# A change to a kernel

A Trainium2 kernel in Tile. Each change is traced through the code before it is run; then its result is given, and at the end why.

## The inputs

From the reference program:

~~~python
D_MODEL = 1024
BATCH = 1
SEQ = 512
DEPTH = 2
N_A_LAYERS = DEPTH // 2
N_B_LAYERS = DEPTH - N_A_LAYERS
HEAD_DIM = 64
MIX_WIDTH = D_MODEL
MEM_HEADS = 4
MEM_WIDTH = MEM_HEADS * HEAD_DIM
MAIN_WIDTH = MIX_WIDTH - MEM_WIDTH
CHUNK = 128
A_GROUPS = 6
A_GROUP_DIM = MAIN_WIDTH // A_GROUPS
FOX_HEADS = MAIN_WIDTH // HEAD_DIM
Q_BLOCK = 128
N_MEM = 256
D_FF = -(-8 * D_MODEL // (3 * 256)) * 256
RMS_EPS = 1e-6
LN_EPS = 1e-5
FORGET_BIAS = 4.0
kernel_name = "yoco_gmlp_fox_memory_hybrid"
_drawn_inputs = setup_inputs
def setup_inputs(seed: int = 0) -> dict:
    key = jax.random.key(seed)
    ks = jax.random.split(key, 24)
    f32 = jnp.float32
    def dense(k, shape, fan_in):
        return jax.random.normal(k, shape, f32) * (fan_in ** -0.5)
    def gain(k, shape):
        return 1.0 + 0.05 * jax.random.normal(k, shape, f32)
    x = jax.random.normal(ks[0], (BATCH, SEQ, D_MODEL), f32)
    mem = jax.random.normal(ks[1], (BATCH, N_MEM, D_MODEL), f32)
    w_shared_kv = jnp.concatenate([
        dense(ks[19], (D_MODEL, 2 * MAIN_WIDTH), D_MODEL),
        0.1 * dense(ks[20], (D_MODEL, FOX_HEADS), D_MODEL)], axis=-1)
    return {
        'x': x,
        'mem': mem,
        'ln_mix_pre': gain(ks[2], (DEPTH, D_MODEL)),
        'ln_mix_post': gain(ks[3], (DEPTH, D_MODEL)),
        'ln_ffn_pre': gain(ks[4], (DEPTH, D_MODEL)),
        'ln_ffn_post': gain(ks[5], (DEPTH, D_MODEL)),
        'ln_mem': gain(ks[6], (DEPTH, D_MODEL)),
        'w_mem_kv': dense(ks[7], (DEPTH, D_MODEL, 2 * MEM_WIDTH), D_MODEL),
        'w_out': dense(ks[8], (DEPTH, MIX_WIDTH, D_MODEL), MIX_WIDTH),
        'w_ffn_gate': dense(ks[9], (DEPTH, D_MODEL, D_FF), D_MODEL),
        'w_ffn_up': dense(ks[10], (DEPTH, D_MODEL, D_FF), D_MODEL),
        'w_ffn_down': dense(ks[11], (DEPTH, D_FF, D_MODEL), D_FF),
        'w_in_a': dense(ks[12], (N_A_LAYERS, D_MODEL, 2 * MAIN_WIDTH + MEM_WIDTH), D_MODEL),
        'w_spatial': dense(ks[13], (N_A_LAYERS, A_GROUPS, CHUNK, CHUNK), CHUNK),
        'b_spatial': 1.0 + 0.05 * jax.random.normal(ks[14], (N_A_LAYERS, A_GROUPS, CHUNK), f32),
        'ln_v_g': gain(ks[15], (N_A_LAYERS, MAIN_WIDTH)),
        'ln_v_b': 0.02 * jax.random.normal(ks[16], (N_A_LAYERS, MAIN_WIDTH), f32),
        'ln_shared': gain(ks[17], (D_MODEL,)),
        'w_shared_kv': w_shared_kv,
        'b_forget': FORGET_BIAS + 0.1 * jax.random.normal(ks[18], (FOX_HEADS,), f32),
        'w_in_b': dense(ks[21], (N_B_LAYERS, D_MODEL, MAIN_WIDTH + MEM_WIDTH), D_MODEL),
    }
def setup_inputs(seed=0):
    import zlib
    import numpy as np
    out = dict(_drawn_inputs(seed))
    spreads = {}
    factors = {'ln_mem': 5.18,
     'ln_v_b': 5.969,
     'b_forget': 28.472,
     'b_spatial': 2.788,
     'ln_v_g': 4.021,
     'ln_shared': 8.0}
    for name, (base, spread) in spreads.items():
        noise = np.random.default_rng([zlib.crc32(name.encode()), seed]).standard_normal(out[name].shape)
        drawn = base * np.exp(spread * noise) if base else spread * noise
        out[name] = jnp.asarray(drawn.astype(out[name].dtype))
    for name, factor in factors.items():
        out[name] = (out[name] * factor).astype(out[name].dtype)
    return out
~~~

## The kernel

This version passes the check below. Parts that the changes do not touch are left out, as marked.

~~~python
from contextlib import ExitStack, contextmanager
from itertools import cycle
import concourse.bass as bass
import concourse.tile as tile
from concourse import mybir
from concourse._compat import with_exitstack
F32 = mybir.dt.float32
F32R = mybir.dt.float32r
BF16 = mybir.dt.bfloat16
AF = mybir.ActivationFunctionType
ALU = mybir.AluOpType
AX = mybir.AxisListType
PSUM = bass.MemoryType.PSUM
P = 128
T = 512
D = 1024
KT = 8
TB = T // P
NMEM = 256
# ... lines 20 to 27 left out
WIDE = 256 + HEADS
# ... lines 29 to 33 left out
def hybrid(ctx: ExitStack, tc: tile.TileContext, i: dict, out: bass.AP):
# ... lines 35 to 38 left out
    tp = ctx.enter_context(tc.tile_pool(name="temps", bufs=4))
    wp = ctx.enter_context(tc.tile_pool(name="weights", bufs=4))
    sp = ctx.enter_context(tc.tile_pool(name="small", bufs=8))
    pp = ctx.enter_context(tc.tile_pool(name="psum", bufs=3, space=PSUM))
    hp = ctx.enter_context(tc.tile_pool(name="rows", bufs=1))
    dp = ctx.enter_context(tc.tile_pool(name="scratch", bufs=1, space=bass.MemoryType.DRAM))
    n_of = {}
    last_load, last_exp, last_split, last_hi, last_turn = ([None] for _ in range(5))
    def name(s):
        n_of[s] = n_of.get(s, 0) + 1
        return f"{s}_{n_of[s]}"
    def act(s, dt=F32R, shape=(P, T)):
        return ap.tile(list(shape), dt, tag="a", name=name(s))
# ... lines 52 to 65 left out
    for _ in range(9):
# ... lines 67 to 96 left out
    def pair_of_parts(n=512, aside=False):
        if aside:
            return act("whi"), act("wlo")
        return tuple(wp.tile([P, 2 * WIDE], F32R, tag=t, name=name("w" + t), bufs=8)[:, :n] for t in ("hi", "lo"))
    def cut(pair, w):
        return [(pair[0][:, d : d + w], pair[1][:, d : d + w]) for d in range(0, pair[0].shape[1], w)]
    def raw_tile():
        return wp.tile([P, 1024], F32, tag="raw", name=name("raw"), bufs=4)
    def loaded(src, raw=None):
        raw = raw_tile() if raw is None else raw
        load(raw, src)
        return raw
    def prepared(src, shape, eng=None):
        raw = wp.tile([P, 1024], F32, tag="raw", name=name("raw"), bufs=4)
        n = shape[0] * shape[1]
        dst = raw[:, :n].rearrange("p (a b) -> p a b", a=src.shape[1]) if len(src.shape) == 3 else raw[:, :n]
        load(dst, src)
        return weight_parts(raw, shape, eng)
    def weight_parts(raw, shape, eng=None):
        n = shape[0] * shape[1]
        parts = []
        for d in range(0, n, 512):
            pair = pair_of_parts(min(512, n - d))
            split(raw[:, d : min(d + 512, n)], *pair, eng)
            parts += cut(pair, shape[1])
        return parts
    two_sums, to_sum, credit, last_pow, last_scale = {}, [], [0, 0], [], []
    def load(dst, src):
        last_load[0] = nc.sync.dma_start(dst, src)
        credit[1] += credit[0]
        if credit[1] >= 1:
            credit[1] -= 1
            sums_ahead()
    def sums_ahead():
        if not to_sum:
            return
        w, layer, m = to_sum.pop(0)
        both = two_sums[w, layer, m] = dp.tile([P, 1040], F32, tag=name("sums"), name=name("sums"))[:, :1024]
        with behind(last_load[0]):
            if w == "w_out":
                four = both.rearrange("p (m k c) -> p m k c", m=4, k=2)
                c = slice(256 * m, 256 * m + 128)
                for dh in range(2):
                    nc.sync.dma_start(four[:, :, dh, :],
                                      i[w][layer, 4 * dh : 4 * dh + 4, :, c].rearrange("m p c -> p m c"))
                more = i[w][layer, 4:8, :, 256 * m : 256 * m + 256].rearrange("m p c -> p m c")
                G.dma_start(both.rearrange("p (m c) -> p m c", m=4), more, accum_op=ALU.add)
            elif w == "w_down":
                four = both.rearrange("p (m k c) -> p m k c", m=4, k=2)
                for dh in range(2):
                    nc.sync.dma_start(four[:, :, dh, :],
                                      i[w][layer, 4 * dh : 4 * dh + 4, :, m, :].rearrange("m p c -> p m c"))
                more = i[w][layer, 4:8, :, m : m + 2, :].rearrange("m p k c -> p m (k c)")
                with behind(*(last_pow if m == 2 else ())):
                    G.dma_start(both.rearrange("p (m c) -> p m c", m=4), more, accum_op=ALU.add)
            else:
# ... lines 153 to 171 stand in the diff
    def token_products(o, x, w, tb, start, stop):
        c = slice(tb * P, (tb + 1) * P)
        mm3(o.rearrange("p (m c) -> p m c", c=P), (x[0][:, c], x[1][:, c]), w, start, stop)
    def mm3(o, w, x, start, stop, more=False):
        PE.matmul(o, w[0], x[0], start=start, stop=False, skip_group_check=more)
        PE.matmul(o, w[0], x[1], start=False, stop=False, skip_group_check=more)
        return PE.matmul(o, w[1], x[0], start=False, stop=stop, skip_group_check=more)
    def group(ws, xs, cols, tags, nk=KT, what="ps", after={}, lag=0):
        c0, c1 = cols
        outs = [ps(t, (P, c1 - c0), s=what) for t in tags]
        def step(b, k):
            return mm3(outs[b], ws[b][k], (xs[k][0][:, c0:c1], xs[k][1][:, c0:c1]), k == 0, k == nk - 1)
        last = len(ws) - 1
        for k in range(nk):
            for b in range(last):
                end = step(b, k)
            for x in range(0 if k == lag else k, k + 1) if k >= lag else ():
                end = step(last, x)
            if k in after:
                with behind(end):
                    after[k]()
        return outs
    def queue(blocks):
        fs, loads = [], {}
        for load, some in blocks:
            loads.setdefault(max(len(fs) - 3, 0), []).append(load)
            fs += some
        def run(n):
            for f in (*loads.get(n, ()), fs[n]):
                f()
        return [lambda n=n: run(n) for n in range(len(fs))]
    def take(pieces, n):
        some = pieces[:n]
        del pieces[:n]
        return some
    @contextmanager
    def behind(*some):
        with ExitStack() as stack:
            for x in some:
                stack.enter_context(tc.issue_after(x.ins))
            yield
    def later(src_dst):
        with tc.issue_after(last_load[0].ins):
            for dst, src in src_dst:
                nc.sync.dma_start(dst, src)
    def split(src, hi, lo, eng=None):
        last_hi[0] = A.copy(hi, src)
        last_split[0] = last_hi[0], (eng or V).tensor_sub(lo, src, hi)
    def scaled_parts(src, g, hi, lo):
        last_hi[0] = A.activation(hi, src, AF.Copy, scale=g)
        return V.scalar_tensor_tensor(out=lo, in0=src, scalar=g, in1=hi, op0=ALU.mult, op1=ALU.subtract)
# ... lines 223 to 227 left out
    class Norm:
# ... lines 229 to 239 left out
        def finish(self, cols):
# ... lines 241 to 244 left out
            for tb in tbs:
                some = self.sums(tb, cols)
# ... lines 247 to 251 left out
        def sums(self, tb, cols):
# ... lines 253 to 260 left out
    class PairNorm(Norm):
# ... lines 262 to 273 left out
        def sums(self, tb, cols):
# ... lines 275 to 279 left out
    def normed_parts(block, k, cols, hi, lo):
        c0, c1 = cols
        return scaled_parts(h[:, k, c0:c1], gain(block, k), hi[:, c0:c1], lo[:, c0:c1])
    def parts(s):
        return [(act(f"{s}hi"), act(f"{s}lo")) for _ in range(KT)]
# ... lines 285 to 287 left out
    def load_mem():
        tiles = [plain("mem", (P, 2, NMEM)) for _ in range(KT // 2)]
        for k2, t in enumerate(tiles):
            nc.sync.dma_start(t, i["mem"][:, 2 * k2 : 2 * k2 + 2, :])
        return tiles
# ... lines 293 to 307 left out
    def mem_inputs(layer, memt):
        xs = []
        for k in range(KT):
            t = act("mparts", shape=(P, 2, NMEM))
            scaled_parts(memt[k // 2][:, k % 2, :], gain(G_MEM + layer, k), t[:, 0, :], t[:, 1, :])
            xs.append((t[:, 0, :], t[:, 1, :]))
        return xs
    def mem_project(layer, xs, wk):
        keys = []
        wv = [prepared(i["w_mem_v"][layer, kh], (4, 256)) for kh in range(2)]
        for m in range(2):
# ... lines 319 to 321 left out
            for j in range(2):
                own, other = rows(j)
                both = act("memk", shape=(P, 2, NMEM))
                A.copy(both[own, 0, :], kf[own, :])
                V.tensor_sub(both[own, 1, :], kf[own, :], both[own, 0, :])
                if layer:
                    G.dma_start(both[other, :, :].bitcast(F32), both[own, :, :].bitcast(F32))
                else:
                    A.copy(both[other, 0, :], kf[own, :])
                    V.tensor_sub(both[other, 1, :], kf[own, :], both[own, 0, :])
                keys.append(both)
        vals = []
        for mt in range(2):
# ... lines 335 to 341 left out
            vals.append(act("memv", shape=(P, MH, 2, 64)))
            split(vf.rearrange("p (a b) -> p a b", a=MH), vals[mt][:, :, 0, :], vals[mt][:, :, 1, :])
        return keys, vals
    def store(src, mixed, m):
        mixed[m] = act("mixedhi"), act("mixedlo")
        split(src, *mixed[m])
    joined = {}
    def join(o, mixed, m, j, whole=None):
        own, _ = rows(j)
# ... lines 351 to 357 left out
        if j:
            return (lambda: whole(m, joined[m])) if whole else lambda: split(joined[m], *mixed[m])
    class Softmax:
# ... lines 361 to 374 left out
        def turn(self, n, pieces):
            tr = ps("tr", s="tr")
            hi, lo = temp("pT", dt=F32R), temp("pT", dt=F32R)
# ... lines 378 to 380 left out
            split(tr[:, :w], hi[:, :w], lo[:, :w])
            last_turn[0] = last_hi[0]
            self.tr[n] = hi, lo
# ... lines 384 to 408 left out
    class FoxHead(Softmax):
# ... lines 410 to 414 left out
        def logits(self, tb):
            qa, qc, ka, kc = self.parts
# ... lines 417 to 447 left out
    def attend(heads, before={}, between={}):
# ... lines 449 to 451 left out
        for n, u in enumerate(list(heads) + [None]):
# ... lines 453 to 456 left out
            for what in steps:
# ... lines 458 to 463 left out
                elif what[0] in "SN":
                    if u:
                        (u.logits if what[0] == "S" else u.norm)(x)
                elif r and x in r.blocks:
                    rest = (r.transpose if what[0] == "T" else r.values)(x)
                    if rest:
                        late.append(rest)
# ... lines 471 to 474 left out
    def mem_heads(layer, q, mixed, whole=None):
        heads = [MemHead(layer, pr, j, q, mixed, whole) for pr in range(2) for j in range(2)]
        return heads
    def layer_a():
        a = parts("a")
        pre = Norm()
        wq, w0 = ([], []), []
        raws = [wp.tile([P, 1024], F32, tag="raw", name=name("raw"), bufs=4) for _ in range(4)]
        def some_weights(raw, src, half, parts, w):
            c = slice(512 * half, 512 * half + 512)
            last_load[0] = nc.sync.dma_start(raw[:, c], src[:, c])
            pair = pair_of_parts()
            split(raw[:, c], *pair)
            parts.extend(cut(pair, w))
        def first_rows():
            pair = pair_of_parts()
            w = raws[2][:, :512]
# ... lines 492 to 496 left out
            for k in range(2):
                hi, lo = (t[:, 256 * k : 256 * k + 256] for t in pair)
                with behind(*ends):
                    V.tensor_copy(hi, w[:, 256 * k : 256 * k + 256])
                    V.tensor_sub(lo, w[:, 256 * k : 256 * k + 256], hi)
                ends = [normed_parts(G_MIX_PRE, k, cols, *a[k]) for cols in ((FULL,) if k else HALVES)]
            w0.extend(cut(pair, 256))
        def query_weights(m, half):
            some_weights(raws[m], i["w_a_q"][m], half, wq[m], P)
        def first_value_weights(n):
            some_weights(raws[2 + n // 2], i["w_a_v"][0, n // 2], n % 2, w0, 256)
# ... lines 508 to 549 left out
        def value_block(j):
            w, o = [], []
            def load():
                for kh in range(2):
                    w.extend(prepared(i["w_a_v"][j, kh], (4, 256)))
            def piece(tk, kh):
                if kh == 0:
                    o.append(ps("mm", (P, 256), s="v"))
# ... lines 558 to 564 left out
            return load, [lambda tk=tk, kh=kh: piece(tk, kh) for tk in range(TB) for kh in range(2)]
        with tc.tile_pool(name="sgu", bufs=1) as lp:
# ... lines 567 to 584 left out
            qf = [plain("q") for _ in range(2)]
# ... lines 586 to 594 left out
            q = [(act("q"), act("q")) for _ in range(2)]
            for f, pair in zip(qf, q):
                stacked(f, FULL, pair)
            mem_kv.append(mem_project(0, xs, wk))
# ... lines 599 to 604 left out
            wsf = wp.tile([P, 1024], F32, tag="raw", name="wsf", bufs=4)
# ... lines 606 to 610 left out
            def spatial_parts():
                for g in range(0, NG, 2):
                    both = wp.tile([P, 2 * WIDE], F32R, tag="hi" if g else "lo", name=name("whi"), bufs=8)[:, :512] \
                        .rearrange("p (a b c) -> p a b c", a=2, b=2)
                    split(wsf[:, g * P : (g + 2) * P].rearrange("p (a c) -> p a c", a=2), both[:, :, 0, :], both[:, :, 1, :])
                    two_ws.append(both)
                    ws.extend(both[:, n] for n in range(2))
            def spatial_bias():
# ... lines 619 to 621 left out
                for n, both in enumerate(two_ws):
                    o = ps("lg", (P, 2, P), s="rows")
                    for part in range(2):
                        PE.matmul(o, tri[:, 384:], both[:, :, part, :], start=part == 0, stop=part == 1)
# ... lines 626 to 635 left out
            def gate_weights(n):
                while len(wu) < min(n, NG):
                    wu.append(prepared(i["w_a_u"][len(wu)], (KT, P)))
            def gate_piece(k):
                if k == 0:
                    gate_weights(1)
                    gate.append(ps("mm"))
                mm3(gate[0], wu[0][k], a[k], k == 0, k == KT - 1)
            def gate_inputs(m):
                gate_weights(m + 2)
                [o] = group([wu[m]], a, FULL, ["lg"]) if m else gate
                us.append(plain("u"))
# ... lines 648 to 650 left out
            to_sum.extend(("w_out", 0, q) for q in range(2))
            pairs = OutPairs(0)
            between[1].append(sums_ahead)
            between[2].append(sums_ahead)
            between[1].append(spatial_parts)
            between[3].append(spatial_bias)
            between[4] = [lambda k=k: gate_piece(k) for k in range(KT)]
            attend(mem_heads(0, q, mixed, pairs.whole), between=between)
# ... lines 659 to 670 left out
            def normed(j):
                for tp2 in range(2):
                    vt = vg[j, tp2]
                    for n in range(2):
                        tk = 2 * tp2 + n
                        if n:
                            A.activation(vt[:, n, :], vt[:, n, :], AF.Identity, bias=nb[:, tk : tk + 1],
                                         scale=rv[:, tk : tk + 1])
                        else:
                            V.tensor_scalar(out=vt[:, n, :], in0=vt[:, n, :], scalar1=mv[:, tk, 0:1],
                                            scalar2=rv[:, tk : tk + 1], op0=ALU.subtract, op1=ALU.mult)
                    hi, lo = act("vhi", shape=(P, 2, 256)), act("vlo", shape=(P, 2, 256))
                    split(vt, hi, lo)
                    vp[j, tp2] = (hi, lo)
            def spatial(g):
                t = temp("s", (P, TB, P))
                c = slice((g % 2) * P, (g % 2 + 1) * P)
                for tp2 in range(2):
                    o = ps("mm", (P, 2, 2, P), s="s")
                    hi, lo = vp[g // 2, tp2]
                    for n in range(2):
                        PE.matmul(o[:, n], hi[:, n, c], ws[g], start=True, stop=False)
                        PE.matmul(o[:, n, 1, :], lo[:, n, c], ws[g][:, 0, :], start=False, stop=True)
                    two = t[:, 2 * tp2 : 2 * tp2 + 2, :]
                    V.scalar_tensor_tensor(out=two, in0=o[:, :, 0, :], scalar=vcols[:, g : g + 1],
                                           in1=bsp[:, g, :].unsqueeze(1).to_broadcast([P, 2, P]),
                                           op0=ALU.mult, op1=ALU.add)
                    V.scalar_tensor_tensor(out=two, in0=o[:, :, 1, :], scalar=vcols[:, g : g + 1], in1=two,
                                           op0=ALU.mult, op1=ALU.add)
                t2 = temp("sgu")
                V.tensor_mul(t2, t.rearrange("p a b -> p (a b)"), us[g])
                if g < 2:
                    pairs.whole(g, t2)
                else:
                    store(t2, mixed, g)
            to_sum.extend(("w_gate", 0, 6 + 2 * j) for j in range(8))
            credit[0] = 0.5
            gate_inputs(0)
            stats()
            gate_inputs(1)
            normed(0)
            gate_inputs(2)
# ... lines 713 to 722 stand in the diff
            for g in range(3, NG):
                spatial(g)
                for f in take(more, 5 if g < NG - 1 else 4):
                    f()
        return mix_tail(0, mixed, pairs.ys)
    def tail_of(xs, load, ys, eps=None, last=False, turned_sign=False):
        ws, tail_split = {}, [None]
        nk = len(xs)
        ss, v, r = small("ss", 12), small("v"), small("r")
        def tail(tb, halfway=None, ahead=None):
            if not ws:
                for dh in range(2):
                    for kp in range(nk // 2):
                        ws[kp, dh] = load(kp, dh, dh == 1)
                tail_split[0] = last_split[0]
            c = slice(tb, tb + 1)
            final = last and tb == TB - 1
            two = small("two", 1) if final else None
            with_gain = [temp("yg") for _ in range(2)] if final else None
            at = [(0, 0, 4), (1, 0, 2), (1, 2, 4)] if final else [(0, 0, 4), (1, 0, 4)]
            for n, (dh, m0, m1) in enumerate(at):
                o = ps("lg" if dh and m0 == 0 else "mm", s="y")
                cols = slice(m0 * P, m1 * P)
                for k in range(nk):
                    w = [part[:, m0:m1, :] for part in ws[k // 2, dh][k % 2]]
                    token_products(o[:, cols], xs[k], w, tb, k == 0, k == nk - 1)
                y = ys[tb][dh][:, cols]
                (V.tensor_sub if turned_sign and dh else V.tensor_add)(y, o[:, cols], y)
                junk = temp("sq", (P, T), "sq", 3, BF16)
                one = ss[:, 3 * tb + n : 3 * tb + n + 1]
                if final and n == len(at) - 1:
                    V.tensor_tensor_reduce(out=junk[:, cols], in0=y, in1=y, scale=1.0 / D, scalar=two,
                                           op0=ALU.mult, op1=ALU.add, accum_out=v[:, c])
                    rows = ps("lg", s="rows")
                    for k in range(4):
                        PE.transpose(rows[:, k * P : (k + 1) * P], h[:, k, tb * P : (tb + 1) * P], ident)
                    o = ps("mm", s="idle")
                    for x in range(8):
                        PE.transpose(o[:, x % 4 * P : (x % 4 + 1) * P], ident, ident)
# ... lines 762 to 768 left out
                elif n == len(at) - 1:
# ... lines 770 to 783 left out
                return
            first = ahead() if ahead else ()
            def scale():
                with behind(*first):
                    for y in ys[tb]:
                        A.activation(y, y, AF.Copy, scale=r[:, c])
            if ahead:
                return scale
            scale()
        return tail, ys, tail_split
    def turned(ys, k, tbs, out):
        for n, tb in enumerate(tbs):
            PE.transpose(out[:, n * P : (n + 1) * P], ys[tb][k // 4][:, k % 4 * P : (k % 4 + 1) * P], ident)
    def residual(o, k, cols, post):
        c0, c1 = cols
        V.scalar_tensor_tensor(out=h[:, k, c0:c1], in0=o, scalar=gain(post, k), in1=h[:, k, c0:c1],
                               op0=ALU.mult, op1=ALU.add)
    def out_part(layer, mixed):
        ys = [[None] * 2 for _ in range(TB)]
        def block(dh):
            w, o = [], []
            def load():
                for kp in range(2):
                    w.extend(out_weights(layer, kp, dh))
            def piece(tb, n):
                if n == 0:
                    o.append(ps("mm", s="y"))
                for k in range(2 * n, 2 * n + 2):
                    token_products(o[tb], mixed[ORDER[k]], w[k], tb, k == 0, k == 3)
                if n == 1:
                    ys[tb][dh] = plain("y")
                    A.copy(ys[tb][dh], o[tb])
            return load, [lambda tb=tb, n=n: piece(tb, n) for tb in range(TB) for n in range(2)]
        return ys, [block(dh) for dh in range(2)]
    class OutPairs:
        ORDERED = (0, 2, 3, 1, 6, 5, 4)
        def __init__(self, layer):
            self.layer, self.waiting, self.pairs = layer, {}, []
            self.ys = [[None] * 2 for _ in range(TB)]
# ... lines 823 to 830 stand in the diff
            flat = lambda x: x.rearrange("p a b -> p (a b)")
            t = temp("tsum")
            one = act("mixedhi"), act("mixedlo")
            split(u1, *one)
            V.tensor_sub(t[:, left], u1[:, right], u0[:, right])
            V.tensor_sub(u0[:, right], u0[:, left], u0[:, right])
            V.scalar_tensor_tensor(out=t[:, right], in0=u0[:, right], scalar=-1.0, in1=u1[:, right],
                                   op0=ALU.mult, op1=ALU.subtract)
            zero = act("mixedhi"), act("mixedlo")
            split(u0, *zero)
            V.scalar_tensor_tensor(out=u1[:, left], in0=t[:, right], scalar=-1.0, in1=u1[:, left],
                                   op0=ALU.mult, op1=ALU.subtract)
            both, last = (flat(p()), flat(p())), p()
            split(t, *both)
            split(u1[:, left], last[:, 0], last[:, 1])
            half = lambda pair, c: tuple(x[:, c] for x in pair)
            self.pairs.append({0: half(zero, left), 6: half(zero, right), 2: half(one, left), 5: half(one, right),
                               1: half(both, left), 3: half(both, right), 4: (last[:, 0], last[:, 1])})
# ... lines 849 to 869 stand in the diff
                V.tensor_add(r["a11"], r["a21"], r["a11"])
            elif n == 5:
                V.tensor_add(r["a12"], r["a11"], r["a12"])
            src = r[{0: "a11", 1: "s3", 2: "a12", 3: "a11", 4: "a22", 5: "a12", 6: "a21"}[n]]
            w = pair_of_parts()
            split(src, *(x.rearrange("p (m c) -> p m c", c=P) for x in w))
            return w
        def product(self, n, q, w):
            bank = {0: "x", 3: "x", 6: "x", 5: "x", 2: "z", 1: "y", 4: "y"}[n]
            first = n in (0, 2, 1)
            if first and q == 0:
                self.o[bank] = [ps("tr" if bank == "x" else "lg", s="y") for _ in range(2)]
            for t in range(2):
                x = self.pairs[q][n]
                tokens = slice(t * P, (t + 1) * P)
                mm3(self.o[bank][t], tuple(part[:, tokens] for part in x), w, first and q == 0, False, True)
                if q:
                    self.tap(n, t, self.o[bank][t])
        def tap(self, n, t, o):
            ys = self.ys
            if n in (0, 3, 6):
                kept = self.o[n, t] = act("kept", F32)
                A.copy(kept, o)
            if n == 5:
                ys[2 + t][0] = plain("y")
                A.copy(ys[2 + t][0], o)
            elif n in (2, 4, 6):
                tb, dh = {2: (t, 0), 4: (t, 1), 6: (2 + t, 1)}[n]
                ys[tb][dh] = plain("y")
                V.tensor_add(ys[tb][dh], self.o["y"][t] if n == 6 else o, self.o[{2: 0, 4: 3, 6: 6}[n], t])
        def pieces(self):
            order = [(n, q) for n in self.ORDERED for q in range(2)]
            ready = {}
            def begin():
                for x in range(3):
                    ready[x] = self.weights(*order[x])
            def run(x):
                if x + 3 < len(order):
                    ready[x + 3] = self.weights(*order[x + 3])
                self.product(*order[x], ready.pop(x))
            return begin, [lambda x=x: run(x) for x in range(len(order))]
    def mix_tail(layer, mixed, ys):
# ... lines 912 to 918 stand in the diff
        h0, h1 = HALVES
        xs = {} if scaled is not None else parts("xs")
        def turn(half, pairs):
            cols = HALVES[half]
            c0, c1 = cols
            for j in pairs:
                tr = ps("tr", s="yt")
                for x in range(2):
                    turned(ys, 2 * j + x, (2 * half, 2 * half + 1), tr[:, 256 * x : 256 * x + 256])
                for x in range(2):
                    residual(tr[:, 256 * x : 256 * x + 256], 2 * j + x, cols, post)
                    if scaled is None:
                        normed_parts(pre, 2 * j + x, cols, *xs[2 * j + x])
                if scaled is not None:
                    scaled[j, half] = plain("hs", (P, 2, 256))
                    awaited = half == 0 and j == 3
                    if awaited:
                        xs[j, half] = [act(f"xs{n}", shape=(P, 2, 256)) for n in ("hi", "lo")]
                        for x in range(2):
                            scaled_parts(h[:, 2 * j + x, c0:c1], gain(pre, 2 * j + x),
                                         *(t[:, x, :] for t in xs[j, half]))
                    for x in range(2):
                        to, of, by = scaled[j, half][:, x, :], h[:, 2 * j + x, c0:c1], gain(pre, 2 * j + x)
                        if awaited:
                            V.tensor_scalar_mul(to, of, by)
                        else:
                            A.activation(to, of, AF.Copy, scale=by)
                    if not awaited:
                        xs[j, half] = pair_parts("xs", scaled[j, half])
                nnorm.pair(j, cols)
            return last_hi
        def inputs(half):
            if scaled is not None:
                return [tuple(t[:, k % 2, :] for t in xs[k // 2, half]) for k in range(KT)]
            c0, c1 = HALVES[half]
            return [tuple(t[:, c0:c1] for t in xs[k]) for k in range(KT)]
        for tb in range(3):
            tail(tb)
        turn(0, range(2))
# ... lines 958 to 974 left out
    def pair_parts(s, src, room=None):
        hi, lo = room or [act(f"{s}{n}", shape=(P, 2, 256)) for n in ("hi", "lo")]
        split(src, hi, lo)
        return hi, lo
    def combined(xs, scaled, xp):
        t3, d2, t4 = [], [], []
        for j in range(2):
# ... lines 982 to 984 left out
            t3.append(pair_parts("t3", b12))
            V.scalar_tensor_tensor(out=b22, in0=b11, scalar=-1.0, in1=b22, op0=ALU.mult, op1=ALU.subtract)
            d2.append(pair_parts("d2", b22))
            V.scalar_tensor_tensor(out=b21, in0=b22, scalar=-1.0, in1=b21, op0=ALU.mult, op1=ALU.subtract)
            t4.append(pair_parts("t4", b21, [xp.tile([P, 2, 256], F32R, tag="t4", name=name("t4")) for _ in range(2)]))
        def end():
            for j in range(2):
                split(scaled[j, 0], *xs[j, 1])
        halves = lambda pairs: [tuple(t[:, x, :] for t in p) for p in pairs for x in range(2)]
        quadrant = lambda j, half: halves([xs[j, half], xs[j + 1, half]])
        return (quadrant(0, 0), halves(t3), quadrant(2, 0), halves(d2), halves(t4), quadrant(2, 1), quadrant(0, 1)), end
    class Seven:
        def __init__(self, xs, w, layer, m, tag, rows, room=None, raws=None):
            raws = raws or raw_tile
            self.xs, self.tag, self.rows, self.room = xs, tag, rows, room
            self.parts = {}
            if (w, layer, m) in two_sums:
                both, raw = loaded(two_sums[w, layer, m], raws()), loaded(i[w][layer, m], raws())
                self.s3, self.a21 = both[:, :512], both[:, 512:]
                self.a22 = temp("a22")
                nc.sync.dma_start(self.a22, i[w][layer, m + 1, :, 512:])
                self.summed = True
            else:
                raw, more = loaded(i[w][layer, m], raws()), loaded(i[w][layer, m + 1], raws())
                self.a21, self.a22 = more[:, :512], more[:, 512:]
                self.summed = False
            self.a11, self.a12 = raw[:, :512], raw[:, 512:]
        def form(self, n):
            a11, a12, a21, a22 = self.a11, self.a12, self.a21, self.a22
            if n == 7:
                if not self.summed:
                    self.s3 = temp("s3")
                    with behind(last_split[0][1]):
                        V.tensor_add(self.s3, a11, a21)
                        V.tensor_add(a21, a21, a22)
                return self.s3
            if n == 6:
                V.tensor_add(a11, a21, a11)
            elif n == 3:
                V.tensor_add(a12, a11, a12)
            return {1: a11, 2: a12, 3: a12, 4: a22, 5: a21, 6: a11}[n]
        def product(self, o, x, n, more=False):
            pair = pair_of_parts()
            split(self.form(n), *pair)
            for k, w in enumerate(cut(pair, P)):
                mm3(o, w, self.xs[x][k], k == 0 and not more, k == KT // 2 - 1, more)
        def run(self, n):
# ... lines 1032 to 1038 left out
            elif n == 7:
# ... lines 1040 to 1042 left out
            elif n == 6:
                self.product(self.p, 3, 6, True)
                A.copy(self.s2[:, left], self.p)
            elif n == 4:
                self.product(self.q[:, left], 4, 4, True)
            elif n == 2:
                self.product(self.x, 2, 2, True)
                A.copy(self.s1[:, left], self.x)
            elif n == 5:
# ... lines 1052 to 1059 left out
    class Down:
        def __init__(self, layer, k, u0, u1, t):
            self.layer, self.k, self.u0, self.u1, self.t = layer, k, u0, u1, t
            self.parts = {}
        def form(self, n):
            left, right = (slice(*c) for c in HALVES)
            u, c = {0: (self.u0, left), 1: (self.t, left), 2: (self.u1, left), 3: (self.t, right),
                    4: (self.u1, left), 5: (self.u1, right), 6: (self.u0, right)}[n]
            tag, bufs = ("acc", 2) if n == 2 else ("p", 6)
            both = self.parts[n] = tp.tile([P, 2, 256], F32R, tag=tag, name=name("ff"), bufs=bufs)
            split(u[:, c], both[:, 0], both[:, 1])
        def sums(self):
# ... lines 1072 to 1083 left out
        def weights(self, which, raws=None):
            raws = raws or raw_tile
            four = lambda t: t.rearrange("p (m c) -> p m c", m=4)
            sums = four(two_sums["w_down", self.layer, self.k]) if which else None
            if which == 0:
                self.a12 = four(temp("a12"))
                nc.sync.dma_start(self.a12, self.block(0, 1))
            elif which == 1:
                raw, t = four(raws()), four(temp("t"))
                src = i["w_down"][self.layer, :4, :, self.k : self.k + 2, :].rearrange("m p k c -> p m (k c)")
                last_load[0] = nc.sync.dma_start(raw, src)
                last_load[0] = nc.sync.dma_start(t, sums[:, :, P:])
                self.a11, self.a12, self.a21 = raw[:, :, :P], raw[:, :, P:], t
            else:
                raw = raws()
                self.s3, self.a22 = four(raw[:, :512]), four(raw[:, 512:])
                last_load[0] = nc.sync.dma_start(self.s3, sums[:, :, :P])
                last_load[0] = nc.sync.dma_start(self.a22, self.block(1, 1))
        def product(self, n, o, start, stop):
            if n == 3:
                V.tensor_add(self.a11, self.a21, self.a11)
            elif n == 5:
                V.tensor_add(self.a12, self.a11, self.a12)
            src = {0: "a11", 1: "s3", 2: "a12", 3: "a11", 4: "a22", 5: "a12", 6: "a21"}[n]
            if n not in self.parts:
                self.form(n)
            both = self.parts.pop(n)
            w = pair_of_parts()
            split(getattr(self, src), *(x.rearrange("p (m c) -> p m c", c=P) for x in w))
            for t in range(2):
                tokens = slice(t * P, (t + 1) * P)
                mm3(o[t], (both[:, 0, tokens], both[:, 1, tokens]), w, start, stop, True)
    def feed_forward(layer, phase, xp, meanwhile=None):
# ... lines 1117 to 1120 left out
        def hidden(gate, up, f, cols):
# ... lines 1122 to 1129 left out
            split(ff[:, :n], f[0][:, c0:c1], f[1][:, c0:c1])
        fs = [(act("fhi"), act("flo")) for _ in range(2)]
# ... lines 1132 to 1143 left out
        kept_h = dp.tile([P, KT, T], F32, tag=name("rows"), name=name("rows"))
# ... lines 1145 to 1149 left out
        ys = [[None] * 2 for _ in range(TB)]
        kept_y = dp.tile([TB, 2, P, T], F32, tag=name("plain"), name=name("plain"))
        kept = [ps("tr", s="x") for _ in range(2)]
        for tb, dh in [(t, d) for d in range(2) for t in range(2)] + [(t, d) for t in (2, 3) for d in range(2)]:
# ... lines 1154 to 1165 left out
        def places():
            j = len(downs)
            downs.append(Down(layer, 2 + 2 * j, act("u", F32), plain("u"),
# ... lines 1169 to 1174 left out
        def up_rows(row, u, some):
            if row:
                V.scalar_tensor_tensor(out=u, in0=u, scalar=-1.0, in1=gates[1], op0=ALU.mult, op1=ALU.mult)
                if not some:
                    downs[-1].form(2)
            else:
                V.tensor_mul(u, u, gates[0])
            if some:
                split(u, *some[row])
            elif not row:
                downs[-1].sums()
        def sets(m, some=None):
            sums_ahead()
            yield Seven(xs, "w_gate", layer, m, "mm", gate_rows, raws=more_raws if m == 4 else None)
# ... lines 1189 to 1196 left out
        before = lambda: None
# ... lines 1198 to 1219 left out
        o = {0: [ps("mm", s="p") for _ in range(2)], 3: [ps("lg", s="p") for _ in range(2)]}
        one, two, aside = [], [], []
        def tap(n):
            for t in range(2):
                x, y = o[n][t], ys[t]
                z = ys[2 + t]
                if n == 0:
                    one.append(act("ua", F32))
                    A.copy(one[t], x)
                    y[0] = act("ya", F32)
                    V.tensor_add(y[0], x, aside[t])
                elif n == 3:
                    V.tensor_add(one[t], x, one[t])
                elif n == 6:
                    two.append(act("ub", F32))
                    V.tensor_add(two[t], x, one[t])
                elif n == 5:
                    z[0] = act("yb", F32)
                    V.tensor_add(z[0], x, two[t])
                elif n == 1:
# ... lines 1240 to 1258 left out
        for t in range(2):
            aside.append(temp("aside", tag="acc", bufs=2))
            A.copy(aside[t], kept[t])
        first_pass(1, (5,))
        o[6] = [ps("tr", s="p") for _ in range(2)]
# ... lines 1264 to 1267 left out
        o.update({1: [ps("mm", s="q") for _ in range(2)], 4: [ps("lg", s="q") for _ in range(2)]})
# ... lines 1269 to 1285 left out
        fs = [(act("fhi"), act("flo")) for _ in range(4)]
        before = None
# ... lines 1288 to 1308 left out
        return tail_of(fs, lambda kp, dh, aside: down_weights(layer, 18 + 2 * kp, dh, aside), ys, eps, layer == 1, True)
    def layer_b(phase, fp):
        bnorm = PairNorm()
        r4b = bnorm.r4
        qm = [(act("q"), act("q")) for _ in range(2)]
        qs = [plain("q") for _ in range(6)]
# ... lines 1315 to 1330 left out
        def shared_inputs(k0, k1):
            for k in range(k0, k1):
                s_act.append((act("shi"), act("slo")))
                normed_parts(G_SHARED, k, FULL, *s_act[k])
        def pair_block(src, xs, use):
            w, o = [], []
            def load():
                w.extend(prepared(src, (KT, P)))
            def piece(n):
                if n == 0:
                    o.append(ps("mm", s="qk"))
# ... lines 1342 to 1345 left out
            return load, [lambda n=n: piece(n) for n in range(4)]
        def query_block(m):
            return pair_block(i["w_b_q"][m], a, lambda o: queries(m, o, FULL))
        def key_block(m):
            def use(o):
                keys.append(act("k", F32))
# ... lines 1352 to 1358 left out
        def wide_weights(kh):
            raw = loaded(i["w_v"][0, kh])
            if kh == 0:
                later([(wf, i["w_f"]), (bf, i["b_f"].partition_broadcast(P))])
            parts = []
            for x in range(2):
                hi, lo = (t.rearrange("p (a b) -> p a b", a=2) for t in pair_of_parts(2 * WIDE))
                split(raw[:, 512 * x : 512 * x + 512].rearrange("p (a b) -> p a b", a=2),
                      hi[:, :, :256], lo[:, :, :256])
                k = 4 * kh + 2 * x
                split(wf[:, k : k + 2, :], hi[:, :, 256:], lo[:, :, 256:])
                parts += [(hi[:, n, :], lo[:, n, :]) for n in range(2)]
            return parts
        def value_block(j):
            w, o = [], []
            n = WIDE if j == 0 else 256
            def load():
                for kh in range(2):
                    w.extend(prepared(i["w_v"][j, kh], (4, 256)) if j else wide_weights(kh))
            def piece(tk, kh):
                if kh == 0:
                    o.append(ps("mm", (P, n), s="v"))
# ... lines 1381 to 1390 left out
            return load, [lambda tk=tk, kh=kh: piece(tk, kh) for tk in range(TB) for kh in range(2)]
# ... lines 1392 to 1395 left out
        def logarithms():
# ... lines 1397 to 1407 left out
            gates["parts"] = fsmall("lfh", F32R), fsmall("lfl", F32R)
            split(lf, *gates["parts"])
# ... lines 1410 to 1419 left out
        qcs, kcs = [[act(s) for _ in range(2)] for s in ("qc", "kc")]
# ... lines 1421 to 1423 left out
        def pair_split(pr):
            pair["q"], pair["k"] = pair_of_parts(), pair_of_parts()
            split(qs[pr], *pair["q"])
            split(keys[pr], *pair["k"])
        def head_sums(u, n):
            _, qc, _, kc = u.parts
            G.dma_start(qc[66:68, :].bitcast(F32), cc[n : n + 33 : 32, :].bitcast(F32))
            G.dma_start(kc[64:66, :].bitcast(F32), cc[64 + n : 64 + n + 33 : 32, :].bitcast(F32))
        def head_parts(u, n):
            own, other = rows(u.j)
            qc, kc = qcs[n % 2], kcs[n % 2]
            u.parts = qa, qc, ka, kc = act("qa"), qc, act("ka"), kc
# ... lines 1436 to 1441 left out
        heads, before = [], {}
        for n in range(HEADS):
            pr, j = divmod(n, 2)
            u = FoxHead(pr, j, split_vals[pr % 2], mixed)
            def values(u=u):
                for t2 in range(2):
                    src = vals[u.pr // 2, t2][:, :, (u.pr % 2) * P : (u.pr % 2 + 1) * P]
                    dst = u.vals[:, 2 * t2 : 2 * t2 + 2]
                    split(src.rearrange("p a (b c) -> p a b c", b=2), dst[:, :, :, 0, :], dst[:, :, :, 1, :])
            make = lambda u=u, n=n: head_parts(u, n)
            before[n - 1] = [make] if j else [lambda pr=pr: pair_split(pr), make, values]
            heads.append(u)
# ... lines 1454 to 1458 left out
        for tb in range(TB):
            n = T - tb * P
            for x, part in enumerate(gates["parts"]):
# ... lines 1462 to 1482 left out
    def memory():
        xs = mem_inputs(1, load_mem())
        yield
        mem_kv.append(mem_project(1, xs, mem_key_weights(1)))
        yield
    gain_rows = []
    def end_gains():
# ... lines 1490 to 1493 left out
        for dh in range(2):
            gain_rows.append(plain("gr"))
            nc.sync.dma_start(gain_rows[dh], row[4 * dh : 4 * dh + 4, :].rearrange("m c -> (m c)").partition_broadcast(P))
        yield
    with tc.tile_pool(name="ffn0", bufs=4) as xp:
# ... lines 1499 to 1501 left out
    with tc.tile_pool(name="ffn1", bufs=4) as xp:
        tail, ys, _ = feed_forward(1, phase, xp, end_gains())
# ... lines 1504 to 1528 left out
    for tb in range(TB):
        parts = iter((range(4), range(4, 8)))
        done = lambda: give(tb - 1, next(parts))
        tail(tb, done if tb == TB - 1 else None)
        for some in parts if tb else ():
# ... lines 1534 to 1541 left out
def kernel(**inputs):
# ... lines 1543 to 1553 left out
    arrays = {
# ... lines 1555 to 1562 left out
        "w_out": stack(lambda w: flat(_blocks(w)[:, :, ORDER]), x["w_out"]),
# ... lines 1564 to 1586 left out
~~~

## The check

Each version is built for the chip and then run in the instruction-level simulator with its race detector on. The run must end, and the outputs must be finite and agree with the reference within bounds. A version can fail by a data race, a semaphore race, a deadlock, NaN or inf, wrong values, a read of memory that it has not written, or a refusal by the build. The simulator fills memory that was never written with NaN and refuses most reads of bytes that still belong to an earlier tile. Tile gives a tile its slot at its first write; tiles of one tag take their slots in the order in which the code first writes them, while other ready work may be reordered; a deadlock over slots is found when the kernel is built.

## Change 1, to the kernel above

~~~diff
--- before.py
+++ after.py
@@ -153,19 +153,28 @@
                 nc.sync.dma_start(both.rearrange("p (a c) -> p a c", a=2),
                                   i[w][layer, m : m + 2, :, :512].rearrange("a p c -> p a c"))
                 G.dma_start(both, i[w][layer, m + 1], accum_op=ALU.add)
-    def moving_pair(src, aside=False):
+    def moving_pair(src, aside=False, apart=False):
+        parts = []
+        if apart:
+            raws = [act("raw", F32).rearrange("p (m c) -> p m c", m=4) for _ in range(2)]
+            for x in range(2):
+                load(raws[x], src[:, :, x * P : x * P + P])
+            for raw in raws:
+                hi, lo = (t.rearrange("p (m c) -> p m c", m=4) for t in pair_of_parts(aside=aside))
+                split(raw, hi, lo)
+                parts.append((hi, lo))
+            return parts
         raw = wp.tile([P, 1024], F32, tag="raw", name=name("raw"), bufs=4)
         load(raw.rearrange("p (m c) -> p m c", m=4), src)
         four = raw.rearrange("p (m k c) -> p m k c", m=4, k=2)
-        parts = []
         for x in range(2):
             hi, lo = (t.rearrange("p (m c) -> p m c", m=4) for t in pair_of_parts(aside=aside))
             split(four[:, :, x, :], hi, lo)
             parts.append((hi, lo))
         return parts
-    def out_weights(layer, kp, dh, aside=False):
+    def out_weights(layer, kp, dh, aside=False, apart=False):
         return moving_pair(i["w_out"][layer, 4 * dh : 4 * dh + 4, :, 256 * kp : 256 * kp + 256]
-                           .rearrange("m p c -> p m c"), aside)
+                           .rearrange("m p c -> p m c"), aside, apart)
     def down_weights(layer, k, dh, aside=False):
         return moving_pair(i["w_down"][layer, 4 * dh : 4 * dh + 4, :, k : k + 2, :]
                            .rearrange("m p k c -> p m (k c)"), aside)
@@ -713,10 +722,13 @@
             normed(1)
             normed(2)
             for m in range(3, NG):
-                if m == 4:
-                    pairs.load_first()
                 spatial(m - 3)
                 gate_inputs(m)
+                if m == 3:
+                    pairs.forms(6)
+                elif m == 4:
+                    pairs.load_first()
+                    pairs.forms(0)
             pairs.load_more()
             begin, more = pairs.pieces()
             begin()
@@ -823,8 +835,8 @@
             self.raws, self.o = {}, {}
         def whole(self, m, f):
             self.waiting[m] = f
-            if m % 2:
-                self.form(self.waiting[m - 1], f)
+        def forms(self, m):
+            self.form(self.waiting[m], self.waiting[m + 1])
         def form(self, u0, u1):
             left, right = (slice(*c) for c in HALVES)
             p = lambda: tp.tile([P, 2, 256], F32R, tag="p", name=name("ff"), bufs=6)
@@ -849,21 +861,17 @@
         def load_first(self):
             four = lambda t: t.rearrange("p (m c) -> p m c", m=4)
             for q in range(2):
-                raw = raw_tile()
+                raw, both = raw_tile(), raw_tile()
                 load(four(raw), i["w_out"][self.layer, :4, :, 256 * q : 256 * q + 256].rearrange("m p c -> p m c"))
-                self.raws[q] = {"a11": four(raw)[:, :, :P], "a12": four(raw)[:, :, P:]}
+                load(both, two_sums["w_out", self.layer, q])
+                self.raws[q] = {"a11": four(raw)[:, :, :P], "a12": four(raw)[:, :, P:],
+                                "s3": four(both)[:, :, :P], "a21": four(both)[:, :, P:]}
         def load_more(self):
-            four = lambda t: t.rearrange("p (m c) -> p m c", m=4)
-            tiles = {}
-            for x in ("a21", "s3", "a22"):
-                for q in range(2):
-                    tiles[x, q] = four(act(x, F32))
-                    sums = four(two_sums["w_out", self.layer, q])
-                    src = {"s3": sums[:, :, :P], "a21": sums[:, :, P:],
-                           "a22": i["w_out"][self.layer, 4:8, :, 256 * q + P : 256 * q + 256]
-                           .rearrange("m p c -> p m c")}[x]
-                    last_load[0] = nc.sync.dma_start(tiles[x, q], src)
-                    self.raws[q][x] = tiles[x, q]
+            for q in range(2):
+                self.raws[q]["a22"] = act("a22", F32).rearrange("p (m c) -> p m c", m=4)
+                last_load[0] = nc.sync.dma_start(
+                    self.raws[q]["a22"],
+                    i["w_out"][self.layer, 4:8, :, 256 * q + P : 256 * q + 256].rearrange("m p c -> p m c"))
         def weights(self, n, q):
             r = self.raws[q]
             if n == 3:
@@ -912,7 +920,7 @@
         attended = last_exp[0]
         def load(kp, dh, aside):
             with behind(attended):
-                return out_weights(layer, 2 + kp, dh, aside)
+                return out_weights(layer, 2 + kp, dh, aside, layer == 0)
         return tail_of([mixed[k] for k in ORDER[4:]], load, ys, turned_sign=layer == 0)
     def boundary(phase, post, pre, nnorm, dst, block, evac, scaled=None):
         tail, ys, tail_split = phase
~~~

### Trace

1. Hunks in order.
 - `moving_pair` gains `apart`. It loads two `act("raw", F32)` tiles (tag "a", [128,4,128]) by two `load` calls, then splits each. `out_weights` passes the flag on.
 - `layer_a` loop: `load_first` moves from before `spatial(1)` to after `gate_inputs(4)`; `pairs.forms(6)` is added after `gate_inputs(3)` and `pairs.forms(0)` after `load_first`.
 - `OutPairs.whole` now only stores, and `forms(m)` calls `form`.
 - `load_first` takes four tag "raw" tiles (bufs=4) instead of two; s3 and a21 become views of `both`.
 - `load_more` makes two act tiles (a22) instead of six.
 - `mix_tail` passes `layer == 0` as `apart`.

2. Shapes in `moving_pair`. For `w_out`, `src` is `"m p c -> p m c"`, [128,4,256]. `src[:, :, x * P : x * P + P]` is [128,4,128] for x=0 (columns 0:128) and x=1 (128:256). The act tile [128,512] viewed `m=4` has c=128, so it matches. The old `four[:, :, x, :]` took the same columns, so `ws[k // 2, dh][k % 2]` means the same as before. `split` is an ACT copy into F32R and a vector subtract, both SBUF operands starting at partition 0. Legal.

3. Name resolution. `moving_pair` and `load_first` call `load`. The `load` inside `mix_tail` is local there and does not shadow the outer function in either scope. The class method sees the closure of `hybrid`. Closed.

4. Do four raw tiles held at once block another raw request? `gate_weights` uses `prepared`, hence tag "raw". `gate_inputs(m)` calls `gate_weights(m + 2)`, with `min(n, NG)` and NG=6: m=3 fills `wu` to 5 and m=4 fills it to 6. `load_first` comes after `gate_inputs(4)`, and `gate_inputs(5)` finds `len(wu)` already 6 and loads nothing. Had the call stayed where it was, wu[5] would have asked for a fifth tile. From `load_first` until the last piece, the printed code requests no further raw: `weights` takes only `pair_of_parts`, `load_more` takes act.

5. When do the four raws end? The loop g=3,4,5 takes 5, 5 and 4 pieces, in total 14 = 7 products × 2 pairs. All readers precede the return. `tail` runs later, and with `apart` set it needs no raw. The older raws (gate weights, `wsf`) are read by splits already issued, which do not depend on the new loads. The slot wait resolves.

6. Contents of `both`. The sum DRAM tile is viewed `p (m k c)`, m=4, k=2, c=128. The old reads were `sums[:, :, :P]` for s3 and `sums[:, :, P:]` for a21, with `sums` viewed m=4. `load(both, two_sums[...])` copies [128,1024] flat, and `four(both)[:, :, :P]` and `[:, :, P:]` pick the same words. The in-place additions touch a11 and a12 in `raw`, so s3 and a21 remain intact. Views of one tile do not collide: a11 is columns :P and a12 is P:.

7. Are the sums written before that load? `to_sum.extend(("w_out", 0, q) for q in range(2))` is followed by `between[1].append(sums_ahead)` and `between[2].append(sums_ahead)`, ahead of `attend`. The writes and the accumulating DMA precede `load_first` in code, through a Tile DRAM tile, so the dependency is tracked. The Trainium skill warns that two DMAs are not ordered by their queue and need the completion semaphore; Tile generates that from the access to the tile. Closed.

8. Is `a22` ready for its use? `load_more` runs before `pieces`, and n=4 is last in `ORDERED`. `r["a22"]` is [128,4,128] from the same source slice as before. `begin()` needs order entries (0,0), (0,1), (2,0), which are a11, a11, a12, all supplied by `load_first`.

9. Does deferral reorder `self.pairs`? The old order appended when an odd m arrived: the memory-head pair during `attend`, then (0,1) in `spatial(1)`. Now `forms(6)` runs in trip m=3, and `forms(0)` in trip m=4, after `spatial(0)` and `spatial(1)`. `waiting[0]` and `waiting[1]` exist. q=0 remains the memory pair. That memory heads use m=6,7 rests on left-out lines; the width (768/128 = 6 main blocks) agrees. `begin` comes after both forms.

10. Does keeping the inputs longer exhaust slots? `joined[6]` and `joined[7]` now live from `attend` to `forms(6)`; their allocating line is left out. If they are temps of four slots (and temps share one tag), `spatial(0)` needs `s` and `sgu`: 2+2=4. `s` is released after the `tensor_mul`, leaving one slot for `tsum`. Next `spatial(1)` has sgu0 plus two more. If they are act tiles, two are held while form's four are postponed, a net reduction. If plain, two more sit beside `vg` and `us`; `boundary` elsewhere uses eight `ys` and up to eight `hs`. No cycle is visible, though gate lines 648 to 650 are left out.

11. Tag "p" has bufs=6: each `form` takes three, so two forms take six, as before. No other printed "p" request falls between them. Form's act requests come later than before, and `load_more` needs four fewer.

12. Act use in the tail. Each of four calls takes two raw tiles; calls with dh=1 also take four `whi`/`wlo`. Writing order is raw, raw, then parts, per call. Raws end at their splits, which wait on nothing later. By then the 16 `a` tiles, the 12 `vhi`/`vlo` and the pair parts are finished with. For dh=0 the wp pairs number 4 of 8, unchanged. `behind(attended)` ties only ACT instructions to an earlier exp, so no back edge arises.

13. The `credit` count. At 0.5, loads from the assignment through the tail's weights were 5 (wu[1..5]) + 2 + 4 = 11, and are now 5 + 4 + 8 = 17, unless a left-out line changes the rate. That gives 8 sums by then instead of 5, and exactly 8 w_gate entries exist. Sums made earlier read only inputs and write their own `dp` tile. `Seven` tests `in two_sums`, and both branches give the same quantities. `sums_ahead` on an empty list returns, and an entry can only be popped earlier than before, so the later `w_down` lookups still find their keys. `last_pow` being empty would only drop an ordering edge.

14. PSUM is not touched by any hunk: product banks "tr" and "lg" and the start flags remain. Placement of `form` moves only vector and ACT work. A stale read of `u0` after its in-place change would need another reader of `joined[6]` or t2; none is printed.

15. Weighing. The riskiest new access is the pair of `both` raw tiles filling all four raw slots; it closes because `gate_weights(6)` in `gate_inputs(4)` precedes `load_first` and `apart` keeps the tail off that tag. The remaining doubt is slot pressure from the longer-lived `joined` tiles, whose allocation is left out. The forecast is that the version passes.

Verdict before the run: it passes the check (chance of passing: 85 in 100).

### Result

The version passed the check.

## Why change 1 passed

A near version deadlocked:

~~~text
DeadlockException: Deadlock detected!
Tile room_1_2613 (needed by I-2875, InstDMACopy from kernel.py::125) is waiting for a slot of tag 'h' of pool 'rows' (bufs=1); all of that tag's slots are held by h_1_118.
Tile raw_22_1479 (needed by I-1480, InstDMACopy from kernel.py::125) is waiting for a slot of tag 'raw' of pool 'weights' (bufs=4); all of that tag's slots are held by raw_18_1428, raw_19_1429, raw_20_1435, raw_21_1436.
If the tiles on a line above must be live at the same time, raise bufs= for their tag or give some of them another tag.
  line 1589, in kernel: with tile.TileContext(nc) as tc:
~~~

From that version to this one:

~~~diff
--- before.py
+++ after.py
@@ -723,10 +723,11 @@
             normed(2)
             for m in range(3, NG):
-                if m == 4:
-                    pairs.load_first()
-                    pairs.forms(6)
                 spatial(m - 3)
                 gate_inputs(m)
-            pairs.forms(0)
+                if m == 3:
+                    pairs.forms(6)
+                elif m == 4:
+                    pairs.load_first()
+                    pairs.forms(0)
             pairs.load_more()
             begin, more = pairs.pieces()
~~~

The riskiest point is `load_first`. `raw, both = raw_tile(), raw_tile()` for two `q` takes all four tag "raw" slots (`bufs=4`). Their readers in `weights` run only in `pairs.pieces()`, queued after the loop.

`gate_inputs(m)` calls `gate_weights(m + 2)`, capped at `NG` = 6, and each new weight calls `prepared`, one "raw" tile. At m=4 that fetches the sixth, `wu[5]`. Here `gate_inputs(m)` runs before `pairs.load_first()`, and `gate_inputs(5)` fetches nothing.

The near version called `load_first` first. Its message shows `raw_22_1479` waiting on `raw_18_1428`, `raw_19_1429`, `raw_20_1435`, `raw_21_1436`: two by two, as `load_first` makes them. The waiting tile is likely that of `wu[5]`. The holders end only after splits into "hi"/"lo" tiles that come later in tag order than those of `wu[5]`, so nothing frees a slot. The `room_1_2613` line is likely downstream.

The rule comes from the check's text and the message: a tag's tiles are first written in code order, so a request cannot wait on slots that only work behind it in some tag's order frees. Moving `forms(6)` and `forms(0)` is not what the message names.

On a chip. No chip run of this version is shown, and a pass in the simulator leaves that open.

The trace in hindsight. Step 4 decided it: with the old placement "wu[5] would have asked for a fifth tile", which is what the near version's message shows. Step 5's count of 14 pieces and step 13's 11 and 17 loads, counted through the tail's weights, recount correctly. Step 10 rested on left-out lines for where `joined` is allocated, and steps 9 and 13 partly on left-out lines; the pass settles the slot doubt of step 10 for the build.

To carry over. When a change makes a helper hold every slot of a tag until later code, list each later request for that tag before the holders' last reader, including those hidden in prefetch calls such as `gate_weights(m + 2)`.
